# A change to a kernel

A Trainium2 kernel in raw Bass. Each change is traced through the code before it is run; then its result is given, and at the end why.

## The inputs

From the reference program:

~~~python
D_MODEL = 1024
BATCH = 1
SEQ = 1024
DEPTH = 1
N_MIXERS = 2
N_META = 16
CHUNK = 64
FRONT_PAD = CHUNK - N_META
MLSTM_HEADS = 4
MLSTM_DQK = 128
MLSTM_DV = 256
GLA_HEADS = 4
GLA_DK = 128
GLA_DV = 256
GLA_GATE_RANK = 16
GLA_TAU = 16.0
N_GROUPS = 4
EXPERTS_PER_GROUP = 8
N_EXPERTS = N_GROUPS * EXPERTS_PER_GROUP
TOP_K = 2
D_EXPERT = 512
MOE_BLOCK = 128
DEEPNORM_ALPHA = (2.0 * DEPTH) ** 0.25
DEEPNORM_BETA = (8.0 * DEPTH) ** -0.25
LN_EPS = 1e-5
NEG = -1e30
kernel_name = "hybrid_mlstm_gla_hier_moe_deepnorm"
~~~

The reference program's inputs, by name, type and shape:

~~~text
x: float32 [1, 1024, 1024]
meta_tokens: float32 [16, 1024]
l0_w_in: float32 [1024, 3080]
l0_b_gates: float32 [8]
l0_head_norm_w: float32 [1024]
l0_w_out: float32 [1024, 1024]
l0_ln1_g: float32 [1024]
l0_ln1_b: float32 [1024]
l0_w_group: float32 [1024, 4]
l0_b_group: float32 [4]
l0_w_router: float32 [1024, 32]
l0_b_router: float32 [32]
l0_w_gate: float32 [32, 1024, 512]
l0_w_up: float32 [32, 1024, 512]
l0_w_down: float32 [32, 512, 1024]
l0_ln2_g: float32 [1024]
l0_ln2_b: float32 [1024]
l1_w_in: float32 [1024, 3088]
l1_w_gate_up: float32 [16, 512]
l1_b_gate: float32 [512]
l1_head_norm_w: float32 [1024]
l1_w_out: float32 [1024, 1024]
l1_ln1_g: float32 [1024]
l1_ln1_b: float32 [1024]
l1_w_group: float32 [1024, 4]
l1_b_group: float32 [4]
l1_w_router: float32 [1024, 32]
l1_b_router: float32 [32]
l1_w_gate: float32 [32, 1024, 512]
l1_w_up: float32 [32, 1024, 512]
l1_w_down: float32 [32, 512, 1024]
l1_ln2_g: float32 [1024]
l1_ln2_b: float32 [1024]
~~~

## The kernel

This version passes the check below. Parts that the changes do not touch are left out, as marked.

~~~python
import concourse.bass as bass
from concourse import mybir
F32 = mybir.dt.float32
F32R = mybir.dt.float32r
BF16 = mybir.dt.bfloat16
I32 = mybir.dt.int32
U32 = mybir.dt.uint32
ALU = mybir.AluOpType
ACT = mybir.ActivationFunctionType
AX = mybir.AxisListType.X
P = 128
D = 1024
KC = D // P
NMETA = 16
T = 1024
NT = T // P
NG = NT + 1
TA = T + NMETA
# ... lines 19 to 22 left out
ALPHA = 2.0 ** 0.25
EPS = 1e-5
# ... lines 25 to 27 left out
NE = 32
# ... lines 29 to 33 left out
ITEMS = NE + EXTRA
# ... lines 35 to 37 left out
K_TILES = ((0, 3), (3, 6), (6, 8))
# ... lines 39 to 45 left out
def wait(eng, sem, value):
    if isinstance(value, int) and value <= 0:
        return
    eng.wait_ge(sem, value)
def tile_cols(m):
    return slice(NMETA + m * P, NMETA + (m + 1) * P)
def halves(p):
    return slice(p * HALF, (p + 1) * HALF)
def build(nc, hcat, w_in, b_gates, head_norm_w, w_out, ln1_g, ln1_b, w_group, b_group, w_router,
# ... lines 55 to 57 left out
    o_rows = nc.dram_tensor("o_rows", (T, D), F32).ap()
    qk_rows = nc.dram_tensor("qk_rows", (NT, 2, P, H, P), F32).ap()
    h1_dram = nc.dram_tensor("h1_rows", (T, D), F32).ap()
    ys = nc.dram_tensor("expert_rows", (2 * T, D), F32).ap()
# ... lines 62 to 64 left out
    offsets = {}
    def at(name, shape, dt=F32):
        n = 1
        for s in shape[1:]:
            n *= s
        t = nc.alloc_sbuf_tensor_at(name, list(shape), dt, offset=cursor[0])
        offsets[name] = cursor[0]
        cursor[0] += (n * (2 if dt == BF16 else 4) + 31) // 32 * 32
        assert cursor[0] <= nc.sbuf_usable_end, (name, cursor[0])
        return t
    ident = at("ident", [P, P])
# ... lines 76 to 97 left out
    warg = at("warg", [P, NG, H])
    wprev = at("wprev", [P, NG, H])
    bl = at("bl", [H, NG])
    mcar = at("mcar", [H, NG + 1])
    mcl = at("mcl", [H, 2 * NG])
    kTm = at("kTm", [P, H, NMETA])
    bst = at("bst", [P, H, 6])
    bmv = at("bmv", [P, H, 2])
    ep = at("ep", [P, 8, H])
    lst = at("lst", [P, 2, 6])
    lmv = at("lmv", [P, 2, 4])
    lg = at("lg", [P, NT, NL])
    gbc = at("gbc", [P, KC, 2])
    cgb = at("cgb", [P, 2, NL])
    r_iota = at("r_iota", [P, P])
    r_val0 = at("r_val0", [P, 2])
    r_val1 = at("r_val1", [P, NT])
    r_thr = at("r_thr", [P, 8])
    tokrow = at("tokrow", [P, ITEMS], I32)
    dstrow = at("dstrow", [P, ITEMS], I32)
# ... lines 118 to 124 stand in the diff
    frs = at("frs", [P, NT])
    ftmp = at("ftmp", [P, NT])
    slots = cursor[0]
    whi = [at(f"whi{s}", [P, PIECE], F32R) for s in range(2)]
    wlo = [at(f"wlo{s}", [P, PIECE], F32R) for s in range(2)]
    x_at = cursor[0]
    xhi = at("xhi", [P, KC, TA], F32R)
    xlo = at("xlo", [P, KC, TA], F32R)
    work = cursor[0]
    raw = [None, None]
    raw[1] = at("raw1", [P, PIECE])
    raw[0] = at("raw0", [P, PIECE])
    xt_at = cursor[0]
    xt = [at(f"xt{i}", [P, D]) for i in range(2)]
    stage = [at(f"stage{i}", [P, 512]) for i in range(3)]
    gate_at = cursor[0]
    gT = at("gT", [4 * H, NG, P])
    at_ = at("aT", [H, NG, P])
    cm = at("cm", [H, NG, P])
    selpos = at("selpos", [H, H, P])
    cursor[0] = gate_at
    xtm = at("xtm", [NMETA, D])
    cursor[0] = xt_at
    cm_part = [at(f"cm_part{i}", [H, T], BF16) for i in range(3)]
    cursor[0] = offsets["gT"]
    wi = at("wi", [H, T])
    cursor[0] = offsets["aT"]
    wi_part = [at(f"wi_part{i}", [H, T], BF16) for i in range(2)]
    cursor[0] = xt_at + 3 * T * 2
    wi_part.append(at("wi_part2", [H, T], BF16))
    raw_out = [raw[1], nc.alloc_sbuf_tensor_at("raw_out1", [P, PIECE], F32, offset=offsets["wlo1"])]
    cursor[0] = offsets["raw0"]
# ... lines 157 to 163 left out
    assert cursor[0] <= offsets["stage0"]
    cursor[0] = offsets["stage0"]
    g1 = at("g1", [P, D])
    b1 = at("b1", [P, D])
    num = at("num", [P, H, DV + 1])
    osig = [at(f"osig{i}", [P, D]) for i in range(2)]
# ... lines 170 to 173 left out
    def over(t, name, shape, dt=F32):
        return nc.alloc_sbuf_tensor_at(name, list(shape), dt, offset=offsets[t])
    hres = [over(f"qkT{i}", f"hres{i}", [P, D]) for i in range(2)]
    z1 = [over(f"osig{i}", f"z1_{i}", [P, D]) for i in range(2)]
    h1t = [over(f"vext{i}", f"h1t{i}", [P, D]) for i in range(2)]
    h1T = over("cst", "h1T", [P, KC, P])
# ... lines 180 to 184 left out
    cursor[0] = offsets["raw0"]
    xg = [at(f"xg{i}", [P, D]) for i in range(2)]
# ... lines 187 to 192 left out
    yt = [at(f"yt{i}", [P, D]) for i in range(2)]
    tix = [at(f"tix{i}", [P, 1], I32) for i in range(2)]
    dix = [at(f"dix{i}", [P, 1], I32) for i in range(2)]
    cursor[0] = offsets["cm_rows"]
# ... lines 197 to 207 left out
    assert cursor[0] <= offsets["hnw"]
    r_rhsx = [over("r_oh", f"r_rhsx{i}", [P, 2, NT, 2, EXTRA], BF16)[:, i] for i in range(2)]
    cursor[0] = offsets["qsT"]
    r_ohr = [at(f"r_ohr{i}", [P, 2, P], BF16) for i in range(2)]
    r_rhs = [at(f"r_rhs{i}", [P, 2, 2, NE], BF16) for i in range(2)]
    r_junk = at("r_junk", [P, 2, NE])
    r_t1 = at("r_t1", [P, NE])
    r_big = at("r_big", [P, NE])
    r_g4 = at("r_g4", [P, NT, GROUPS])
    r_s = at("r_s", [P, 4, NT])
    cursor[0] = offsets["qsT"]
    r_ohrx = at("r_ohrx", [P, NT, 2, P], BF16)
    cursor[0] = offsets["qsT"]
    r_pr = at("r_pr", [P, NT, 2, NE], BF16)
    r_c8 = at("r_c8", [P, NT, 2, 8])
    assert cursor[0] <= offsets["r_kn"]
    cursor[0] = offsets["yt1"]
    r_cnt = at("r_cnt", [P, NE])
    r_ex8 = at("r_ex8", [P, NE, 8])
    r_e = at("r_e", [1, 3, ITEMS])
    r_cmp = at("r_cmp", [1, EXTRA, NE])
# ... lines 229 to 237 stand in the diff
    N_BANK = (4, 5)
    U_BANK = (6, 7)
    Z_BANK = (0, 1, 4, 5)
    LIST_COLS = slice(0, NE)
    RANK_COLS = slice(64, 64 + NE)
    COUNT_COLS = slice(128, 128 + NE)
    CC_COLS = slice(384, 384 + NL)
    S = {}
    def sem(name):
        if name not in S:
            S[name] = nc.alloc_semaphore(name)
        return S[name]
    first_landed = [sem(f"first_landed{s}") for s in range(4)]
    raw_landed = [sem(f"raw_landed{s}") for s in range(2)]
    out_landed = [sem(f"out_landed{s}") for s in range(2)]
    ex_landed = [[sem(f"ex_landed{k}_{p}") for p in range(2)] for k in range(3)]
    e_hi = [sem(f"e_hi{k}") for k in range(3)]
    e_lo = [sem(f"e_lo{k}") for k in range(3)]
    xt_landed = [sem(f"xt_landed{s}") for s in range(2)]
    stored = [sem(f"stored{s}") for s in range(3)]
    qk_landed = [sem(f"qk_landed{s}") for s in range(2)]
    o_landed = [sem(f"o_landed{s}") for s in range(2)]
    res_landed = [sem(f"res_landed{s}") for s in range(2)]
    h1_stored = [sem(f"h1_stored{s}") for s in range(2)]
    gathered = [sem(f"gathered{s}") for s in range(2)]
# ... lines 263 to 270 stand in the diff
        v_mm v_cp ones_ready kx_mm ks_done ksm_done e_mm ew_done s_mm sw_done b_row_mm qs_done n_mm num_done
        u_mm c_done rs_done nn_done gated_done ot_mm o_hi o_lo y_mm z_done h1_done ht_mm ht_cp lg_mm lg_done
# ... lines 273 to 279 stand in the diff
    down_w = w_down.rearrange("e (p k) n -> e p (k n)", k=FC)
    def piece_src(g):
        return w_in[:, COLS[g] * 512:(COLS[g] + 1) * 512].rearrange("(p k) n -> p k n", k=KC)
    def unit(u):
        if u < Q0:
            return ("o", u // NT, u % NT)
        if u < K0:
            return ("q", (u - Q0) // H, (u - Q0) % H)
        return ("k", (u - K0) // H, (u - K0) % H)
    block = nc.Block()
    block.__enter__()
    VU = [(0, 0), (NT, 0), (0, 1), (NT, 1)] + [(m, q) for m in range(1, NT) for q in range(2)]
    def lo_count(g):
        return 4 + 2 * g
    def units_stored(s, u):
        return 16 * len(range(s, u + 1, 3))
    @block.sync
    def _(sp):
        vec = lambda v, n: v.rearrange("(a n) -> a n", a=1).to_broadcast([n, v.shape[0]])
        def load_piece(g):
# ... lines 300 to 305 left out
        for part in range(4):
            c = slice(part * 1024, (part + 1) * 1024)
# ... lines 308 to 388 left out
        load_expert(0, 0, 2)
        sp.wait_ge(gathered[0], 16)
        load_expert(1, 1, 0)
        sp.wait_ge(N["routed_n"], 1)
        pairs_m1 = sp.value_load(npm1[0:1, 0:1], min_val=NE // 2 - 1, max_val=ITEMS // 2 - 1)
        def expert_of(j):
            return sp.value_load(eidx[0:1, bass.ds(j, 1)], min_val=0, max_val=NE - 1)
        with sp.Fori(0, pairs_m1) as i:
            for par in range(2):
                j = i * 2 + (1 + par)
                e = expert_of(j)
                load_expert(j, e, 1)
                load_expert(i * 2 + (2 + par), expert_of(i * 2 + (2 + par)), 0)
                load_expert(j, e, 2)
        j = pairs_m1 * 2 + 1
        e = expert_of(j)
        load_expert(j, e, 1)
        load_expert(j, e, 2)
        sp.wait_ge(N["g_mm"], pairs_m1 * 4 + 4)
        sp.dma_start(g2, vec(ln2_g, P)).then_inc(N["ln2_in"], 16)
# ... lines 409 to 424 stand in the diff
        g.memset(ident[:], 0.0)
        g.memset(upto[:], 1.0)
        g.memset(selpos[:], 0.0)
        g.memset(sel[:], 0.0)
        g.memset(onesb[:], 1.0)
        g.memset(identb[:], 0.0)
        g.memset(beforeb[:], 1.0)
        g.memset(maskb[:], 0.0)
        pool.drain()
        g.affine_select(out=ident[:], in_=ident[:], compare_op=ALU.not_equal, fill=1.0, base=0, pattern=[[-1, P]], channel_multiplier=1).then_inc(N["consts"], 1)
        g.affine_select(out=identb[:], in_=identb[:], compare_op=ALU.not_equal, fill=1.0, base=0, pattern=[[-1, P]], channel_multiplier=1)
        g.affine_select(out=upto[:], in_=upto[:], compare_op=ALU.is_ge, fill=0.0, base=0, pattern=[[1, P]], channel_multiplier=-1)
        g.affine_select(out=beforeb[:], in_=beforeb[:], compare_op=ALU.is_gt, fill=0.0, base=0, pattern=[[1, P]], channel_multiplier=-1)
        g.affine_select(out=maskb[:], in_=maskb[:], compare_op=ALU.is_ge, fill=NEG, base=0, pattern=[[1, P]], channel_multiplier=-1)
        g.affine_select(out=selpos[:], in_=selpos[:], compare_op=ALU.not_equal, fill=1.0, base=0, pattern=[[-1, H], [0, P]], channel_multiplier=1)
        for i in range(3):
            g.affine_select(out=sel[:], in_=sel[:], compare_op=ALU.not_equal, fill=1.0, base=-H * i, pattern=[[-1, H], [0, P]], channel_multiplier=1)
            pool.drain()
        g.memset(ones[:], 1.0).then_inc(N["consts"], 1)
        g.iota(r_iota[:].bitcast(I32), [[1, P]], base=0, channel_multiplier=0)
# ... lines 445 to 452 left out
        def store(u):
# ... lines 454 to 458 left out
            else:
                t0, t1 = ((0, 4), (4, 8))[a] if kind == "q" else K_TILES[a]
                dst = qk_rows[t0:t1, 0 if kind == "q" else 1, :, b, :].rearrange("n d t -> d n t")
                pool.dma_start(dst, stage[s][:, 0:(t1 - t0) * P].rearrange("d (n t) -> d n t", t=P)).then_inc(stored[s], 16)
# ... lines 463 to 472 left out
        last_token, last_row = pool.to_reg(T - 1), pool.to_reg(2 * T - 1)
        def gather(j, b):
# ... lines 475 to 485 left out
            g.indirect_dma_start(xg[b][:], None, h1_dram[0:T, :], bass.IndirectOffsetOnAxis(rows.bitcast(U32), 0),
                                 bounds_check=last_token, oob_is_err=False).then_inc(gathered[b], 16)
        def scatter(j, b):
            jj = slice(j, j + 1) if isinstance(j, int) else bass.ds(j, 1)
            wait(pool, scattered[b], (j - b) * 8)
            g.tensor_copy(dix[b][:], dstrow[:, jj]).then_inc(dix_ready[b], 2)
            wait(pool, N["y_cp"], j * 2 + 2)
            wait(pool, dix_ready[b], j - b + 2)
            pool.sem_inc(N["pool_passed"], 1)
            g.indirect_dma_start(ys[0:2 * T, :], bass.IndirectOffsetOnAxis(dix[b][:].bitcast(U32), 0), yt[b][:], None,
# ... lines 496 to 514 left out
    def _(act):
        a = nc.scalar
        def hi_count_part(g, part):
            act.wait_ge(raw_landed[g % 2], 16 * (g // 2 + g % 2))
            c = halves(part)
            a.activation(whi[g % 2][:, c], raw[g % 2][:, c], ACT.Copy).then_inc(N["hi_done"], 1)
# ... lines 521 to 523 left out
        def hi_first(part):
            act.wait_ge(first_landed[part], 16)
            c = slice(part * 1024, (part + 1) * 1024)
            a.activation(whi[0][:, c], raw[0][:, c], ACT.Copy).then_inc(N["hi_done"], 1)
        def wo_hi(q, ks_):
            act.wait_ge(out_landed[q], 16)
            act.wait_ge(N["v_mm"], len(VU) - 1 + q)
            for k in ks_:
                c = slice(k * 512, (k + 1) * 512)
                a.activation(whi[q][:, c], raw_out[q][:, c], ACT.Copy, scale=hnw[:, k:k + 1]).then_inc(N["wo_hi"], 1)
        def x_hi(n):
            for q in (2 * n, 2 * n + 1):
                half = q % 2
                act.wait_ge(N["xT_mm"], q + 1)
                a.activation(xhi[:, 4 * half:4 * half + 4, tile_cols(n)], ps[4 + q % 4][:].rearrange("p (k t) -> p k t", k=4), ACT.Copy).then_inc(N["x_hi"], 1)
        def x_hi_meta():
            act.wait_ge(N["xT_mm"], 2 * NT + 1)
            a.activation(xhi[:, :, 0:NMETA], ps[4][:, 0:KC * NMETA].rearrange("p (k t) -> p k t", k=KC), ACT.Copy).then_inc(N["x_hi"], 1)
        def evac(u):
# ... lines 543 to 548 left out
            elif kind == "q":
                a.activation(stage[s][:], ps[s][:], ACT.Copy, scale=QSCALE).then_inc(N["unit_cp"], 1)
            else:
                w = K_SPLIT[grp][1] - K_SPLIT[grp][0]
                m0 = NMETA if grp == 0 else 0
                if grp == 0:
                    a.activation(kTm[:, h, :], ps[s][:, 0:NMETA], ACT.Copy)
                a.activation(stage[s][:, 0:w - m0], ps[s][:, m0:w], ACT.Copy).then_inc(N["unit_cp"], 1)
# ... lines 557 to 561 left out
        a.activation(wg16[:, :, 0:2 * H], wg_raw[:], ACT.Copy).then_inc(N["wg_hi"], 1)
# ... lines 563 to 591 left out
        def v_evac(i):
            m, q = VU[i]
            act.wait_ge(N["v_mm"], i + 1)
            if m == NT:
                act.wait_ge(N["cm_in"], 48)
                act.wait_ge(N["wi_in"], 48)
                a.activation(vext[1][0:NMETA, 2 * q:2 * q + 2, 0:DV], ps[V_BANK[q]][0:NMETA, :].rearrange("p (h d) -> p h d", h=2), ACT.Copy).then_inc(N["v_cp"], 1)
            else:
                wait(act, N["u_mm"], 4 * m if m else 0)
                a.activation(vext[m % 2][:, 2 * q:2 * q + 2, 0:DV], ps[V_BANK[q]][:].rearrange("p (h d) -> p h d", h=2), ACT.Copy).then_inc(N["v_cp"], 1)
        def exps(c):
            act.wait_ge(N["e_mm"], c + 1)
            wait(act, N["n_mm"], 4 * c)
            for h in range(H):
                last = a.activation(ew[:, h, :], ps[F_BANK[0]][:, h * P:(h + 1) * P], ACT.Exp, bias=ga[:, 1 + c, h:h + 1])
            last.then_inc(N["ew_done"], 1)
        def normalise(c):
            act.wait_ge(N["rs_done"], c + 1)
            for h in range(H):
                last = a.activation(num[:, h, 0:DV], num[:, h, 0:DV], ACT.Identity, bias=ep[:, 7, h:h + 1], scale=ep[:, 5, h:h + 1])
            last.then_inc(N["nn_done"], 1)
        def gated_hi(c):
            for q in range(2):
                act.wait_ge(N["ot_mm"], 2 * c + q + 1)
                a.activation(xhi[:, 4 * q:4 * q + 4, tile_cols(c)], ps[U_BANK[q]][:].rearrange("p (k t) -> p k t", k=4), ACT.Copy).then_inc(N["o_hi"], 1)
        def copies(c):
            wait(act, N["gated_done"], c)
            for h in range(H):
                act.wait_ge(N["n_mm"], 4 * c + h + 1)
                a.activation(num[:, h, :], ps[N_BANK[h % 2]][:, 0:DV + 1], ACT.Copy).then_inc(N["num_done"], 1)
        def logit_constants():
            act.wait_ge(N["cc_mm"], 1)
            a.activation(ccs[:], ps[N_BANK[0]][0:2, CC_COLS], ACT.Copy).then_inc(N["cc_cp"], 1)
            for k in range(KC):
                last = a.activation(wgr[:, k, :], wgr[:, k, :], ACT.Copy, scale=gbc[:, k, 0:1])
# ... lines 627 to 654 left out
        def h1_store(i):
            act.wait_ge(N["h1_done"], i + 1)
            act.dma_start(h1_dram[i * P:(i + 1) * P, :], h1t[i % 2][:]).then_inc(h1_stored[i % 2], 16)
        def z_T(i):
            for q in range(2):
# ... lines 660 to 663 left out
                a.activation(h1T[:, 4 * q:4 * q + 4, :], ps[U_BANK[q]][:].rearrange("p (k t) -> p k t", k=4), ACT.Copy).then_inc(N["ht_cp"], 1)
        def hi_expert(j, k, p):
            wait(act, ex_landed[k][p], j * 16 + 16)
            if k == 0:
                wait(act, N["g_mm"], j * 2 + (p - 1))
# ... lines 669 to 672 left out
            a.activation(whi[k][:, halves(p)], raw_e[k][:, halves(p)], ACT.Copy).then_inc(e_hi[k], 1)
        def xg_hi(j, b):
            for q in range(2):
# ... lines 676 to 678 left out
                a.activation(xghi[b][:, 4 * q:4 * q + 4, :].rearrange("p k t -> p (k t)"), ps[q][:], ACT.Copy).then_inc(N["xg_hi"], 1)
        def silu(j):
            wait(act, N["g_mm"], j * 2 + 2)
            wait(act, N["gu_done"], j)
            a.activation(sg[:], ps[2][:], ACT.Silu).then_inc(N["silu_done"], 1)
        def hidden_hi(j):
            wait(act, N["guT_mm"], j + 1)
            wait(act, N["y2_mm"], j * 3)
            a.activation(ghi[:].rearrange("p k t -> p (k t)"), ps[4][:], ACT.Copy).then_inc(N["g_hi"], 1)
        def y_out(j, b, q):
            if q == 0:
                wait(act, scattered[b], (j - b) * 8)
            wait(act, N["y2_mm"], j * 3 + (1 + 2 * q))
            a.activation(yt[b][:, q * 512:(q + 1) * 512], ps[5 + q][:], ACT.Copy).then_inc(N["y_cp"], 1)
        for i in range(NT - 1):
            z_T(i)
            h1_store(i)
        act.wait_ge(N["y_mm"], 2 * NT - 1)
        for p in range(2):
            hi_expert(0, 0, p)
        z_T(NT - 1)
        h1_store(NT - 1)
        for k in (1, 2):
            for p in range(2):
                hi_expert(0, k, p)
        xg_hi(0, 0)
        hi_expert(1, 0, 0)
        xg_hi(1, 1)
        hi_expert(1, 0, 1)
        silu(0)
        act.wait_ge(N["routed_n"], 1)
# ... lines 710 to 726 stand in the diff
            if ahead == 2:
                hi_expert(j + 2, 0, 0)
            if ahead:
                silu(j + 1)
            if ahead == 2:
                hi_expert(j + 2, 0, 1)
# ... lines 733 to 739 stand in the diff
            if ahead:
                hi_expert(j + 1, 2, 1)
        item(0, 0)
        item(1, 1)
        with act.Fori(1, pairs_m1) as i:
            item(i * 2, 0)
# ... lines 746 to 757 stand in the diff
        tt, ts, stt = v.tensor_tensor, v.tensor_scalar, v.scalar_tensor_tensor
# ... lines 759 to 764 stand in the diff
                tt(tmp, y, y, ALU.mult)
                dve.drain()
                stt(tmp, tmp, -0.5, x, ALU.mult, ALU.mult)
                dve.drain()
                stt(y, tmp, 1.5, y, ALU.add, ALU.mult)
                dve.drain()
        def rsqrt_column(y, x, tmp):
            ts(x, x, EPS, None, ALU.add)
            dve.drain()
            ts(y.bitcast(I32), x.bitcast(I32), -0.5, float(0x5F3759DF), ALU.mult, ALU.add)
            ts(x, x, -0.5, None, ALU.mult)
            dve.drain()
            for _ in range(3):
                stt(tmp, y, y, x, ALU.mult, ALU.mult)
                dve.drain()
                stt(y, tmp, 1.5, y, ALU.add, ALU.mult)
                dve.drain()
        def lo(g):
            for part in range(2):
                dve.wait_ge(N["hi_done"], lo_count(g - 1) + part + 1)
                c = halves(part)
                tt(wlo[g % 2][:, c], raw[g % 2][:, c], whi[g % 2][:, c].bitcast(F32), ALU.subtract).then_inc(N["lo_done"], 1)
        def lo_first(part):
            dve.wait_ge(N["hi_done"], part + 1)
            c = slice(part * 1024, (part + 1) * 1024)
            tt(wlo[0][:, c], raw[0][:, c], whi[0][:, c].bitcast(F32), ALU.subtract).then_inc(N["lo_done"], 1)
        def wo_lo(q, ks_):
            for k in ks_:
                dve.wait_ge(N["wo_hi"], KC * q + k + 1)
                c = slice(k * 512, (k + 1) * 512)
                stt(wlo[q][:, c], raw_out[q][:, c], hnw[:, k:k + 1], whi[q][:, c].bitcast(F32), ALU.mult, ALU.subtract).then_inc(N["wo_lo"], 1)
        def x_lo(n):
            for q in (2 * n, 2 * n + 1):
                half = q % 2
                dve.wait_ge(N["x_hi"], q + 1)
                cols = (slice(None), slice(4 * half, 4 * half + 4), tile_cols(n))
                tt(xlo[cols], ps[4 + q % 4][:].rearrange("p (k t) -> p k t", k=4), xhi[cols].bitcast(F32), ALU.subtract).then_inc(N["x_lo"], 1)
# ... lines 802 to 823 left out
        tt(gts[:], rows16[:, :, 0:2 * H], bg[:].unsqueeze(1).to_broadcast([P, NG, 2 * H]), ALU.add)
        dve.drain()
        tt(gts[:], gts[:], rows16[:, :, 2 * H:], ALU.add)
        dve.drain()
        stt(glf[:], gts[:, :, H:2 * H], -1.0, gts[:, :, H:2 * H], ALU.mult, ALU.max).then_inc(N["g_cols"], 1)
        lo(2)
        dve.wait_ge(N["g_logs"], 1)
        ts(gtmp[:], gtmp[:], 1.0, None, ALU.add).then_inc(N["g_cols"], 1)
        dve.wait_ge(N["g_logs"], 2)
        stt(glf[:], gts[:, :, H:2 * H], 0.0, gtmp[:], ALU.min, ALU.subtract).then_inc(N["g_cols"], 1)
# ... lines 834 to 845 left out
        for n in range(NG):
# ... lines 847 to 849 left out
            tt(mcar[:, n + 1:n + 2], bl[:, n:n + 1], cm[:, n, w - 1:w], ALU.add)
# ... lines 851 to 856 left out
        ts(cm_part[0][:], cm_flat, -1.0, None, ALU.mult)
        dve.drain()
        stt(at_[:, 0:NT, :].rearrange("p n t -> p (n t)"), cm_flat, -1.0, cm_part[0][:], ALU.mult, ALU.subtract)
# ... lines 860 to 871 left out
        stt(garg[:, 0, 1:, :], gb[:, 1:, :], -1.0, gcm[:], ALU.mult, ALU.subtract)
# ... lines 873 to 902 left out
        def head_norm(c):
# ... lines 904 to 907 left out
            stt(ep[:, 0, :], den, -1.0, den, ALU.mult, ALU.max)
# ... lines 909 to 920 left out
            rsqrt(ep[:, 6, :], ep[:, 4, :], ep[:, 3, :])
            tt(ep[:, 5, :], ep[:, 6, :], ep[:, 2, :], ALU.mult)
            dve.drain()
            stt(ep[:, 7, :], mean, -1.0, ep[:, 5, :], ALU.mult, ALU.mult).then_inc(N["rs_done"], 1)
# ... lines 925 to 929 left out
        def gated_lo(c):
            for q in range(2):
                dve.wait_ge(N["o_hi"], 2 * c + q + 1)
                cols = (slice(None), slice(4 * q, 4 * q + 4), tile_cols(c))
                tt(xlo[cols], ps[U_BANK[q]][:].rearrange("p (k t) -> p k t", k=4), xhi[cols].bitcast(F32), ALU.subtract).then_inc(N["o_lo"], 1)
        def state(c):
            for h in range(H):
                dve.wait_ge(N["u_mm"], 4 * c + 5 + h)
                stt(cst[:, h, :], cst[:, h, :], wprev[:, 1 + c, h:h + 1], ps[U_BANK[h % 2]][:, 0:DV + 1], ALU.mult, ALU.add).then_inc(N["c_done"], 1)
                if c == NT - 2:
                    wo_lo(0, range(4 + h, 5 + h))
        def residual(i, q):
            s = slice(q * 512, (q + 1) * 512)
# ... lines 943 to 947 left out
            stt(z1[i % 2][:, s], hres[i % 2][:, s], ALPHA, ps[Z_BANK[(2 * i + q) % 4]][:], ALU.mult, ALU.add).then_inc(N["z_done"], 1)
        def norm_sums(i):
# ... lines 950 to 960 left out
            stt(h1t[b][:], z[:], lmv[:, b, 0:1], g1[:], ALU.subtract, ALU.mult)
        def norm_rows(i):
            b = i % 2
            rsqrt_column(lmv[:, b, 2:3], lmv[:, b, 1:2], lmv[:, b, 3:4])
            stt(h1t[b][:], h1t[b][:], lmv[:, b, 2:3], b1[:], ALU.mult, ALU.add).then_inc(N["h1_done"], 1)
# ... lines 966 to 968 left out
        def logit_terms():
# ... lines 970 to 974 left out
            ts(cgb[:, 0, :], cgb[:, 0, :], -1.0, None, ALU.mult)
            tt(cgb[:, 1, :], cgb[:, 1, :], bgr[:], ALU.add)
# ... lines 977 to 979 left out
        def top_two(i):
            b, row = i % 2, lg[:, i, :]
            dve.wait_ge(N["lg_mm"], i + 1)
            stt(row, cgb[:, 0, :], lmv[:, b, 0:1], ps[F_BANK[0]][:, 0:NL], ALU.mult, ALU.add).then_inc(N["lg_done"], 1)
            dve.drain()
            stt(row, row, lmv[:, b, 2:3], cgb[:, 1, :], ALU.mult, ALU.add)
# ... lines 986 to 992 left out
            stt(r_in[:].rearrange("p (g e) -> p g e", g=GROUPS), r_pen[:].unsqueeze(2).to_broadcast([P, GROUPS, PER_GROUP]), NEG,
                row[:, GPAD:].rearrange("p (g e) -> p g e", g=GROUPS), ALU.mult, ALU.add)
# ... lines 995 to 1001 left out
            tt(r_a[:, i, :], r_oh[:, i, 0, :], r_oh[:, i, 1, :], ALU.add).then_inc(N["r_hot"], 1)
            wait(dve, N["list_mm"], i - 1)
            tt(r_rhs[b][:, 0], r_oh[:, i], r_val0[:].unsqueeze(2).to_broadcast([P, 2, NE]), ALU.mult)
            ts(r_rhs[b][:, 1], r_oh[:, i], float(2 * P * i), None, ALU.mult)
            dve.drain()
            tt(r_acum[:, i + 1, :], r_acum[:, i, :], r_a[:, i, :], ALU.add)
        def slots(i):
            dve.wait_ge(N["rk_mm"], i + 1)
            dve.drain()
            for k in range(2):
                stt(r_junk[:, k, :], r_oh[:, i, k, :], 1.0, ps[F_BANK[0]][:, RANK_COLS], ALU.mult, ALU.mult, accum_out=r_rank[:, i, k:k + 1])
# ... lines 1013 to 1016 left out
        def token_rows(bank, cols, at_col):
            n = cols.stop - cols.start
            stt(r_t1[:, 0:n], ps[bank][:, cols], 0.5, r_big[:, 0:n], ALU.is_lt, ALU.mult)
            dve.drain()
            stt(dstrow[:, at_col:at_col + n], ps[bank][:, cols], -1.0, r_t1[:, 0:n], ALU.add, ALU.add)
            dve.drain()
            return ts(tokrow[:, at_col:at_col + n], dstrow[:, at_col:at_col + n], 1, None, ALU.arith_shift_right)
        def item_count():
# ... lines 1025 to 1029 left out
            red(r_ex[:, 0, :], r_ex8[:], ALU.add)
            dve.drain()
            v.tensor_tensor_scan(r_ex[:, 1, :], r_ex[:, 0, :], r_ex[:, 0, :], 0.0, ALU.add, ALU.max)
# ... lines 1033 to 1036 left out
            ts(r_e[:, 2, 0:1], r_ex[0:1, 1, NE - 1:NE], float(NE - 1), None, ALU.add)
            dve.drain()
            red(r_e[:, 1, 0:EXTRA], r_cmp[:], ALU.add)
            v.tensor_copy(npm1[:, 1:2], r_e[:, 2, 0:1])
            dve.drain()
            ts(r_e[:, 0, NE:], r_e[:, 1, 0:EXTRA], float(NE - 1), None, ALU.min)
            ts(npm1[:, 0:1], npm1[:, 1:2], 1, None, ALU.arith_shift_right)
            dve.drain()
            v.tensor_copy(eidx[:], r_e[:, 0, :])
            ts(npm1[:, 2:3], npm1[:, 0:1], -1.0, None, ALU.add).then_inc(N["routed_n"], 1)
        def past_128():
# ... lines 1048 to 1052 left out
            red(flat(r_kn[:, 0]), r_c8[:].rearrange("p n k j -> p (n k) j"), ALU.add)
            red(flat(r_kn[:, 1]), r_pr[:].rearrange("p n k e -> p (n k) e"), ALU.add)
        def past_128_items():
# ... lines 1056 to 1058 left out
            stt(slot, over_c, -float(P), rank, ALU.mult, ALU.add)
            tt(base, base, over_c, ALU.add)
            dve.drain()
            stt(item_x, over_c, 1.0, base, ALU.min, ALU.mult)
            dve.drain()
            tt(r_eq[:].rearrange("p n k j -> p (n k) j"), r_iota[:, 1:EXTRA + 1].unsqueeze(1).to_broadcast([P, 2 * NT, EXTRA]),
               item_x.unsqueeze(2).to_broadcast([P, 2 * NT, EXTRA]), ALU.is_equal)
            dve.drain()
            tt(r_rhsx[0], r_eq[:], r_val0[:].unsqueeze(1).unsqueeze(3).to_broadcast([P, NT, 2, EXTRA]), ALU.mult)
            tt(r_rhsx[1], r_eq[:], r_val1[:].unsqueeze(2).unsqueeze(3).to_broadcast([P, NT, 2, EXTRA]), ALU.mult)
        def past_128_slots():
            slot = r_kn[:, 2].rearrange("p n k -> p (n k)")
            tt(r_ohrx[:].rearrange("p n k s -> p (n k) s"), r_iota[:].unsqueeze(1).to_broadcast([P, 2 * NT, P]), slot.unsqueeze(2).to_broadcast([P, 2 * NT, P]), ALU.is_equal).then_inc(N["rx_done"], 1)
        def rows_past_128():
            dve.wait_ge(N["rx_mm"], 1)
            v.memset(r_big[:], 1e6)
            dve.drain()
            token_rows(U_BANK[1], slice(0, EXTRA), NE).then_inc(N["routed_x"], 1)
        def expert_weights():
            tt(r_g4[:], lg[:, :, 0:GROUPS], r_gv[:, :, 0:1].to_broadcast([P, NT, GROUPS]), ALU.subtract)
            tt(r_s[:, 0, :], r_tv[:, :, 1], r_tv[:, :, 0], ALU.subtract).then_inc(N["w_arg"], 1)
            dve.wait_ge(N["w_exp"], 1)
            red(r_s[:, 2, :], r_g4[:], ALU.add)
            ts(r_s[:, 3, :], r_s[:, 1, :], 1.0, None, ALU.add)
            dve.drain()
            tt(r_s[:, 2, :], r_s[:, 2, :], r_s[:, 3, :], ALU.mult)
            dve.drain()
# ... lines 1086 to 1091 stand in the diff
            weigh(c)
            if c < NT - 1:
                scale_k(c)
            if c == NT - 1:
                wo_lo(1, range(4))
            scale_q(c)
            if c:
                gate_rows(c - 1)
            if c == NT - 1:
                wo_lo(1, range(4, 8))
            if c:
                gated_lo(c - 1)
            if c == NT - 2:
                wo_lo(0, range(4))
            if c < NT - 1:
                state(c)
        head_norm(NT - 1)
        residual(0, 0)
        residual(0, 1)
        gate_rows(NT - 1)
        norm_sums(0)
# ... lines 1113 to 1147 left out
        def xg_lo(j, b):
            for q in range(2):
                wait(dve, N["xg_hi"], j * 2 + (q + 1))
                s = slice(4 * q, 4 * q + 4)
# ... lines 1152 to 1155 left out
            tt(gu[:], sg[:], ps[3][:], ALU.mult).then_inc(N["gu_done"], 1)
        def hidden_lo(j):
            wait(dve, N["g_hi"], j + 1)
            tt(glo[:].rearrange("p k t -> p (k t)"), ps[4][:], ghi[:].rearrange("p k t -> p (k t)").bitcast(F32), ALU.subtract).then_inc(N["g_lo"], 1)
        for k in range(2):
            for p in range(2):
                lo_expert(0, k, p)
        xg_lo(0, 0)
        for p in range(2):
            lo_expert(0, 2, p)
        item_count()
        lo_expert(1, 0, 0)
        xg_lo(1, 1)
        lo_expert(1, 0, 1)
        dve.wait_ge(N["routed_n"], 1)
        pairs_m1 = dve.value_load(npm1[0:1, 0:1], min_val=NE // 2 - 1, max_val=ITEMS // 2 - 1)
        def item(j, b, ahead=2):
            times_up(j)
            if ahead:
                lo_expert(j + 1, 1, 0)
# ... lines 1176 to 1181 stand in the diff
                lo_expert(j + 1, 1, 1)
            if ahead == 2:
                lo_expert(j + 2, 0, 0)
                lo_expert(j + 2, 0, 1)
                xg_lo(j + 2, b)
            if ahead:
                lo_expert(j + 1, 2, 0)
                lo_expert(j + 1, 2, 1)
            if isinstance(j, int) and j < 3:
                (past_128, past_128_items, past_128_slots)[j]()
        for j in range(4):
            item(j, j % 2)
        with dve.Fori(2, pairs_m1) as i:
            item(i * 2, 0)
# ... lines 1196 to 1222 stand in the diff
        def mm3(out, lh, ll, rh, rl, first, last):
            t.matmul(out, lh, rh, start=first, stop=False)
            t.matmul(out, lh, rl, start=False, stop=False)
            return t.matmul(out, ll, rh, start=False, stop=last)
        def chunked(w):
            return w[:].rearrange("p (k n) -> p k n", k=KC)
        def x_T(n):
            pe.wait_ge(xt_landed[n % 2], 16 * (n // 2 + 1))
            xv = xt[n % 2][:].rearrange("p (m k) -> p k m", k=KC)
            for half in range(2):
                q = 2 * n + half
                wait(pe, N["x_lo"], q - 3)
                for k in range(4):
                    last = t.transpose(ps[4 + q % 4][:, k * P:(k + 1) * P], xv[:, 4 * half + k, :], ident[:])
                last.then_inc(N["xT_mm"], 1)
        def x_T_meta():
            pe.wait_ge(N["xm_landed"], 16)
            xv = xtm[:].rearrange("p (m k) -> p k m", k=KC)
            pe.wait_ge(N["x_lo"], 2 * NT - 3)
            for k in range(KC):
                last = t.transpose(ps[4][:, k * NMETA:(k + 1) * NMETA], xv[:, k, :], ident[0:NMETA, 0:NMETA])
# ... lines 1244 to 1253 left out
        def qk_unit(u):
# ... lines 1255 to 1258 left out
            wh, wl, hc = chunked(whi[slot]), chunked(wlo[slot]), slice(h * DQ, (h + 1) * DQ)
# ... lines 1260 to 1273 left out
        def gate_tokens():
            pe.wait_ge(N["grow_cp"], 1)
            for n in range(NG):
                last = t.transpose(ps[6][:, n * 4 * H:(n + 1) * 4 * H], gT[:, n, :], ident[0:4 * H, 0:4 * H])
# ... lines 1278 to 1281 left out
        def a_by_head():
            pe.wait_ge(N["g_cols"], 4)
            for n in range(NT):
                t.transpose(ps[4 + n // 4][0:H, (n % 4) * P:(n % 4 + 1) * P], ga[:, n + 1, :], ident[:])
            t.transpose(ps[3][0:H, 0:NMETA], ga[0:NMETA, 0, :], ident[0:NMETA, 0:NMETA])
# ... lines 1287 to 1290 left out
        def maxima():
            pe.wait_ge(N["m_rows"], 1)
            for n in range(NT):
                t.transpose(ps[6][:, n * H:(n + 1) * H], cm[:, n + 1, :], ident[0:H, 0:H])
# ... lines 1295 to 1332 left out
        def values(i, ks_=range(KC)):
            m, q = VU[i]
            c = slice(0, NMETA) if m == NT else tile_cols(m)
# ... lines 1336 to 1363 left out
        def keys(c):
            pe.wait_ge(N["ew_done"], c + 1)
            for h in range(H):
                last = t.transpose(ps[F_BANK[0]][:, h * DQ:(h + 1) * DQ], qkT[c % 2][:, 1, h, :], ident[:])
# ... lines 1368 to 1375 left out
        def meta_state():
            pe.wait_ge(N["gate_exp"], 1)
            pe.wait_ge(N["unit_cp"], UNITS)
            for h in range(H):
                last = t.transpose(ps[F_BANK[0]][0:NMETA, h * DQ:(h + 1) * DQ], kTm[:, h, :], ident[:])
# ... lines 1381 to 1387 left out
        def attend(c):
            pe.wait_ge(N["qs_done"], c + 1)
            pe.wait_ge(N["v_cp"], VU.index((c, 1)) + 1)
# ... lines 1391 to 1403 left out
        def gated_T(c):
# ... lines 1405 to 1407 left out
            for q in range(2):
                wait(pe, N["o_lo"], 2 * c + q - 1)
                for k in range(4):
                    last = t.transpose(ps[U_BANK[q]][:, k * P:(k + 1) * P], gv[:, 4 * q + k, :], ident[:])
# ... lines 1412 to 1428 left out
        def z_T(i):
# ... lines 1430 to 1433 left out
            for q in range(2):
                for k in range(4):
                    last = t.transpose(ps[U_BANK[q]][:, k * P:(k + 1) * P], zv[:, 4 * q + k, :], ident[:])
# ... lines 1437 to 1531 left out
        def rows_T(j, b):
# ... lines 1533 to 1535 left out
            for q in range(2):
                for k in range(4):
                    last = t.transpose(ps[q][:, k * P:(k + 1) * P], xv[:, 4 * q + k, :], ident[:])
                last.then_inc(N["xgT_mm"], 1)
        def up_or_gate(j, b, k, bank, done, chunks=range(KC)):
            wh = whi[k][:].rearrange("p (k n) -> p k n", k=KC)
            wl = wlo[k][:].rearrange("p (k n) -> p k n", k=KC)
            for kk in chunks:
# ... lines 1544 to 1546 left out
                if kk % 4 == 3:
                    last.then_inc(done, 1)
        def gate_begin(j, b):
            wait(pe, N["xg_lo"], j * 2 + 2)
            wait(pe, N["silu_done"], j)
            up_or_gate(j, b, 0, 2, N["g_mm"], range(0, 3))
        def gate_end(j, b):
            up_or_gate(j, b, 0, 2, N["g_mm"], range(3, KC))
# ... lines 1555 to 1557 left out
        def hidden_T(j):
# ... lines 1559 to 1561 left out
            for k in range(FC):
                last = t.transpose(ps[4][:, k * P:(k + 1) * P], gv[:, k, :], ident[:])
            last.then_inc(N["guT_mm"], 1)
        def down(j):
            wait(pe, N["g_lo"], j + 1)
            wait(pe, N["y_cp"], j * 2)
            wh = whi[2][:].rearrange("p (k n) -> p k n", k=FC)
            wl = wlo[2][:].rearrange("p (k n) -> p k n", k=FC)
            for q in range(2):
                c = slice(q * 512, (q + 1) * 512)
# ... lines 1572 to 1580 left out
                gate_begin(j + 1, 1 - b)
            hidden_T(j)
            if isinstance(j, int) and j == 3:
                list_past_128()
            if ahead:
                gate_end(j + 1, 1 - b)
            if ahead == 2:
                rows_T(j + 2, b)
            down(j)
        pe.wait_ge(N["routed"], 1)
        pe.wait_ge(N["lg_done"], NT)
        rows_T(0, 0)
        gate_begin(0, 0)
        gate_end(0, 0)
        rows_T(1, 1)
        pe.wait_ge(N["routed_n"], 1)
        pairs_m1 = pe.value_load(npm1[0:1, 0:1], min_val=NE // 2 - 1, max_val=ITEMS // 2 - 1)
        for j in range(4):
            item(j, j % 2)
        with pe.Fori(2, pairs_m1) as i:
            item(i * 2, 0)
# ... lines 1602 to 1607 stand in the diff
        "b_router", "w_gate", "w_up", "w_down", "ln2_g", "ln2_b"]
def kernel(x, meta_tokens, **params):
    import numpy as np
    import concourse.bacc as bacc
    from concourse.bass_utils import run_bass_kernel_spmd
    nc = bacc.Bacc("TRN2", target_bir_lowering=False, num_devices=1)
    x = np.asarray(x)
    rows = np.concatenate([np.asarray(meta_tokens), x[0]])
    arrays = {"hcat": rows}
    args = [nc.dram_tensor("hcat", rows.shape, F32, kind="ExternalInput").ap()]
    for name in _INS:
        arrays["l0_" + name] = np.ascontiguousarray(params["l0_" + name])
        args.append(nc.dram_tensor("l0_" + name, arrays["l0_" + name].shape, F32, kind="ExternalInput").ap())
    out = nc.dram_tensor("out", (T, D), F32, kind="ExternalOutput").ap()
    build(nc, *args, out)
    r = run_bass_kernel_spmd(nc, [arrays], core_ids=[0])
    return r.results[0]["out"].reshape(1, T, D)
~~~

## The check

Each version is built for the chip and then run in the instruction-level simulator with its race detector on. The run must end, and the outputs must be finite and agree with the reference within bounds. A version can fail by a data race, a semaphore race, a deadlock, NaN or inf, wrong values, a read of memory that it has not written, or a refusal by the build. The simulator fills memory that was never written with NaN and refuses most reads of bytes that still belong to an earlier tile.

## Change 1, to the kernel above

~~~diff
--- before.py
+++ after.py
@@ -118,7 +118,7 @@
     eidx = at("eidx", [1, ITEMS], I32)
     npm1 = at("npm1", [1, 4], I32)
     wts = at("wts", [P, NT, 2])
-    fsum = at("fsum", [P, NT])
+    fsum = at("fsum", [P, NT, 2])
     fneg = at("fneg", [P, NT])
     fsq = at("fsq", [P, NT])
     fvar = at("fvar", [P, NT])
@@ -229,9 +229,11 @@
     assert cursor[0] <= offsets["tix0"]
     hh = [over(("raw1", "whi0")[n // 4], f"hh{n}", [P, 4, D])[:, n % 4, :] for n in range(NT)]
     yy = [over(("raw_up", "raw_down", "whi1", "wlo1")[n // 2], f"yy{n}", [P, 2, 2, D])[:, n % 2] for n in range(NT)]
-    ln2_gb = over("wlo0", "ln2_gb", [P, 4, D])
+    ln2_gb = over("wlo0", "ln2_gb", [P, 2, D])
     g2, b2 = ln2_gb[:, 0, :], ln2_gb[:, 1, :]
-    PAIR = 2
+    diags = nc.alloc_sbuf_tensor_at("diags", [P, 11, P], F32, offset=offsets["wlo0"] + 2 * D * 4)
+    BY_PE = (1, 3, 4, 6, 7)
+    SUM_BANK = {1: (0, 1), 3: (2, 3), 4: (4, 7), 6: (5, 6), 7: (0, 1)}
     ps = [nc.alloc_psum_tensor(f"bank{i}", [P, 512], F32) for i in range(8)]
     V_BANK = (0, 1)
     F_BANK = (2, 3)
@@ -263,8 +265,7 @@
     tix_ready = [sem(f"tix_ready{s}") for s in range(2)]
     dix_ready = [sem(f"dix_ready{s}") for s in range(2)]
     scattered = [sem(f"scattered{s}") for s in range(2)]
-    y_landed = [sem(f"y_landed{n}") for n in range(NT)]
-    h_landed = [sem(f"h_landed{n}") for n in range(NT)]
+    rows_landed = [sem(f"rows_landed{n}") for n in range(NT)]
     names = """wg_in small_in xm_landed ln1_in consts xT_mm x_hi x_lo wg_hi wg_lo wo_hi wo_lo grow_mm grow_cp
         gtok_mm g_cols g_logs b_mm aT_mm m_rows mb_mm g_arg gate_exp
         wi_arg wi_exp cm_split wi_split cm_in wi_in hi_done lo_done unit_mm unit_cp
@@ -273,7 +274,7 @@
         cc_mm cc_cp cc_out cc_in wg_scaled r_hot rk_mm r_slot list_mm cnt_mm routed routed_n
         rx_done rx_mm routed_x w_arg w_exp pool_passed
         xgT_mm xg_hi xg_lo g_mm silu_done u2_mm gu_done guT_mm g_hi g_lo y2_mm y_cp
-        ln2_in f_scaled f_sum f_sq f_out out_stored""".split()
+        ln2_in f_scaled diag_in f_mm f_sum f_mean f_sq f_out out_stored""".split()
     N = {n: sem(n) for n in names}
     gate_w = w_gate.rearrange("e (p k) n -> e p (k n)", k=KC)
     up_w = w_up.rearrange("e (p k) n -> e p (k n)", k=KC)
@@ -409,16 +410,24 @@
         sp.dma_start(b2, vec(ln2_b, P)).then_inc(N["ln2_in"], 16)
         for n in range(NT):
             t0 = n * P
-            sp.dma_start(hh[n], h1_dram[t0:t0 + P, :]).then_inc(h_landed[n], 16)
+            sp.dma_start(hh[n], h1_dram[t0:t0 + P, :]).then_inc(rows_landed[n], 16)
         for s in range(2):
             sp.wait_ge(scattered[s], pairs_m1 * 16 + 16)
         for n in range(NT):
+            sp.wait_ge(rows_landed[n], 16)
+        for k in range(2):
+            sp.dma_start(yy[0][:, k, :], ys[0:2 * P, :].rearrange("(p a) d -> a p d", a=2)[k]).then_inc(rows_landed[0], 16)
+        for n in range(1, NT):
             t0 = n * P
-            sp.dma_start(yy[n].rearrange("p a d -> p (a d)"), ys[2 * t0:2 * (t0 + P), :].rearrange("(p a) d -> p (a d)", a=2)).then_inc(y_landed[n], 16)
-        for n in range(NT):
+            sp.dma_start(yy[n].rearrange("p a d -> p (a d)"), ys[2 * t0:2 * (t0 + P), :].rearrange("(p a) d -> p (a d)", a=2)).then_inc(rows_landed[n], 16)
+        for n in range(NT - 1):
             sp.wait_ge(N["f_out"], n + 1)
             sp.dma_start(out[n * P:(n + 1) * P, :], yy[n][:, 0, :]).then_inc(N["out_stored"], 16)
-        sp.wait_ge(N["out_stored"], 16 * NT)
+        for q in range(2):
+            sp.wait_ge(N["f_out"], NT + q)
+            c = slice(q * 512, (q + 1) * 512)
+            sp.dma_start(out[T - P:T, c], yy[NT - 1][:, 0, c]).then_inc(N["out_stored"], 16)
+        sp.wait_ge(N["out_stored"], 16 * (NT + 1))
     @block.gpsimd
     def _(pool):
         g = nc.gpsimd
@@ -710,17 +719,16 @@
         pairs_m1 = act.value_load(npm1[0:1, 0:1], min_val=NE // 2 - 1, max_val=ITEMS // 2 - 1)
         def scale_rows(tiles):
             for n in tiles:
-                act.wait_ge(h_landed[n], 16)
+                act.wait_ge(rows_landed[n], 16)
                 a.activation(hh[n], hh[n], ACT.Copy, scale=ALPHA).then_inc(N["f_scaled"], 1)
         def item(j, b, ahead=2):
             if ahead:
                 hi_expert(j + 1, 1, 0)
                 hi_expert(j + 1, 1, 1)
             if not ahead:
-                scale_rows(range(0, 4))
+                scale_rows((0, 2))
             hidden_hi(j)
             if not ahead:
-                scale_rows(range(4, 6))
                 act.wait_ge(N["w_arg"], 1)
                 a.activation(r_g4[:], r_g4[:], ACT.Exp)
                 a.activation(r_s[:, 1, :], r_s[:, 0, :], ACT.Exp).then_inc(N["w_exp"], 1)
@@ -733,7 +741,7 @@
                 xg_hi(j + 2, b)
             y_out(j, b, 0)
             if not ahead:
-                scale_rows(range(6, 8))
+                scale_rows((5,))
             if ahead:
                 hi_expert(j + 1, 2, 0)
             y_out(j, b, 1)
@@ -746,12 +754,26 @@
             item(i * 2 + 1, 1)
         item(pairs_m1 * 2, 0, ahead=1)
         item(pairs_m1 * 2 + 1, 1, ahead=0)
-        def squares(m):
-            for n in range(m, m + PAIR):
-                act.wait_ge(N["f_sum"], m // PAIR + 1)
-                a.activation(yy[n][:, 0, :], hh[n], ACT.Square, bias=fneg[:, n:n + 1], accum_out=fsq[:, n:n + 1]).then_inc(N["f_sq"], 1)
-        for m in range(0, NT, PAIR):
-            squares(m)
+        def squares(n, done):
+            act.wait_ge(N["f_mean"], done)
+            a.activation(yy[n][:, 0, :], hh[n], ACT.Square, bias=fneg[:, n:n + 1], accum_out=fsq[:, n:n + 1]).then_inc(N["f_sq"], 1)
+        def sums_out(n):
+            for q in range(2):
+                act.wait_ge(N["f_mm"], 2 * BY_PE.index(n) + q + 1)
+                a.activation(hh[n][:, q * 512:(q + 1) * 512], ps[SUM_BANK[n][q]][:], ACT.Copy, accum_out=fsum[:, n, q:q + 1]).then_inc(N["f_sum"], 1)
+        squares(0, 1)
+        sums_out(1)
+        squares(2, 2)
+        squares(1, 3)
+        sums_out(3)
+        squares(3, 4)
+        squares(5, 5)
+        sums_out(4)
+        squares(4, 6)
+        sums_out(6)
+        squares(6, 7)
+        sums_out(7)
+        squares(7, 8)
     @block.vector
     def _(dve):
         v = nc.vector
@@ -759,6 +781,8 @@
         def rsqrt(y, x, tmp):
             ts(x, x, EPS, None, ALU.add)
             dve.drain()
+            newton_rsqrt(y, x, tmp)
+        def newton_rsqrt(y, x, tmp):
             ts(y.bitcast(I32), x.bitcast(I32), -0.5, float(0x5F3759DF), ALU.mult, ALU.add)
             dve.drain()
             for _ in range(3):
@@ -1086,6 +1110,14 @@
             v.reciprocal(wts[:, :, 0], r_s[:, 2, :])
             dve.drain()
             tt(wts[:, :, 1], wts[:, :, 0], r_s[:, 1, :], ALU.mult)
+        def weight_diagonals(j):
+            dve.drain()
+            dve.wait_ge(N["g_mm"], j * 2 + 2)
+            ts(diags[:, 0, :], ident[:], ALPHA, None, ALU.mult)
+            for i, n in enumerate(BY_PE):
+                for k in range(2):
+                    last = ts(diags[:, 1 + 2 * i + k, :], ident[:], wts[:, n, k:k + 1], None, ALU.mult)
+            last.then_inc(N["diag_in"], 1)
         for c in range(NT):
             if c:
                 head_norm(c - 1)
@@ -1176,6 +1208,7 @@
             hidden_lo(j)
             if not ahead:
                 expert_weights()
+                weight_diagonals(j)
             if isinstance(j, int) and j == 3:
                 rows_past_128()
             if ahead:
@@ -1196,27 +1229,56 @@
             item(i * 2 + 1, 1)
         item(pairs_m1 * 2, 0, ahead=1)
         item(pairs_m1 * 2 + 1, 1, ahead=0)
-        for m in range(0, NT, PAIR):
-            pair = slice(m, m + PAIR)
-            for n in range(m, m + PAIR):
-                dve.wait_ge(N["f_scaled"], n + 1)
-                dve.wait_ge(y_landed[n], 16)
-                stt(hh[n], yy[n][:, 0, :], wts[:, n, 0:1], hh[n], ALU.mult, ALU.add)
-            dve.drain()
-            for n in range(m, m + PAIR):
-                stt(hh[n], yy[n][:, 1, :], wts[:, n, 1:2], hh[n], ALU.mult, ALU.add, accum_out=fsum[:, n:n + 1])
-            dve.drain()
-            ts(fneg[:, pair], fsum[:, pair], -1.0 / D, None, ALU.mult).then_inc(N["f_sum"], 1)
-            dve.drain()
-            for n in range(m, m + PAIR):
-                dve.wait_ge(N["ln2_in"], 32)
-                stt(yy[n][:, 1, :], hh[n], fneg[:, n:n + 1], g2, ALU.add, ALU.mult)
-            dve.wait_ge(N["f_sq"], m + PAIR)
-            ts(fvar[:, pair], fsq[:, pair], 1.0 / D, None, ALU.mult)
-            dve.drain()
-            rsqrt(frs[:, pair], fvar[:, pair], ftmp[:, pair])
-            for n in range(m, m + PAIR):
-                stt(yy[n][:, 0, :], yy[n][:, 1, :], frs[:, n:n + 1], b2, ALU.mult, ALU.add).then_inc(N["f_out"], 1)
+        def expert_sum(n):
+            dve.wait_ge(N["f_scaled"], (0, 2, 5).index(n) + 1)
+            dve.wait_ge(rows_landed[n], 32)
+            stt(hh[n], yy[n][:, 0, :], wts[:, n, 0:1], hh[n], ALU.mult, ALU.add)
+            dve.drain()
+            dve.wait_ge(rows_landed[n], 32 + 16 * (n == 0))
+            stt(hh[n], yy[n][:, 1, :], wts[:, n, 1:2], hh[n], ALU.mult, ALU.add, accum_out=fsum[:, n, 0:1])
+            dve.drain()
+            ts(fneg[:, n:n + 1], fsum[:, n, 0:1], -1.0 / D, None, ALU.mult).then_inc(N["f_mean"], 1)
+        def mean_by_pe(n):
+            dve.wait_ge(N["f_sum"], 2 * BY_PE.index(n) + 2)
+            ts(fneg[:, n:n + 1], fsum[:, n, 0:1], fsum[:, n, 1:2], -1.0 / D, ALU.add, ALU.mult).then_inc(N["f_mean"], 1)
+        def centred(n):
+            dve.drain()
+            stt(yy[n][:, 1, :], hh[n], fneg[:, n:n + 1], g2, ALU.add, ALU.mult)
+        def spread(m):
+            cols = slice(m, m + 4)
+            dve.wait_ge(N["f_sq"], m + 4)
+            ts(fvar[:, cols], fsq[:, cols], 1.0 / D, EPS, ALU.mult, ALU.add)
+            dve.drain()
+            newton_rsqrt(frs[:, cols], fvar[:, cols], ftmp[:, cols])
+        def final(n, c=slice(0, D)):
+            stt(yy[n][:, 0, c], yy[n][:, 1, c], frs[:, n:n + 1], b2[:, c], ALU.mult, ALU.add).then_inc(N["f_out"], 1)
+        dve.wait_ge(N["ln2_in"], 32)
+        expert_sum(0)
+        centred(0)
+        expert_sum(2)
+        mean_by_pe(1)
+        centred(2)
+        centred(1)
+        mean_by_pe(3)
+        centred(3)
+        expert_sum(5)
+        spread(0)
+        final(0)
+        final(1)
+        mean_by_pe(4)
+        centred(4)
+        centred(5)
+        final(2)
+        final(3)
+        mean_by_pe(6)
+        centred(6)
+        mean_by_pe(7)
+        centred(7)
+        spread(4)
+        for n in range(4, NT - 1):
+            final(n)
+        for q in range(2):
+            final(NT - 1, slice(q * 512, (q + 1) * 512))
     @block.tensor
     def _(pe):
         t = nc.tensor
@@ -1602,6 +1664,29 @@
             item(i * 2 + 1, 1)
         item(pairs_m1 * 2, 0, ahead=1)
         item(pairs_m1 * 2 + 1, 1, ahead=0)
+        def residual_in(n):
+            pe.wait_ge(rows_landed[n], 16)
+            for q in range(2):
+                t.matmul(ps[SUM_BANK[n][q]][:], diags[:, 0, :], hh[n][:, q * 512:(q + 1) * 512], start=True, stop=False)
+        def experts_in(n):
+            pe.wait_ge(rows_landed[n], 32)
+            for q in range(2):
+                for k in range(2):
+                    last = t.matmul(ps[SUM_BANK[n][q]][:], diags[:, 1 + 2 * BY_PE.index(n) + k, :], yy[n][:, k, q * 512:(q + 1) * 512], start=False, stop=k == 1)
+                last.then_inc(N["f_mm"], 1)
+        pe.wait_ge(N["diag_in"], 1)
+        residual_in(1)
+        residual_in(3)
+        residual_in(4)
+        pe.wait_ge(N["y_cp"], pairs_m1 * 4 + 4)
+        residual_in(6)
+        experts_in(1)
+        experts_in(3)
+        pe.wait_ge(N["f_sum"], 2)
+        residual_in(7)
+        experts_in(4)
+        experts_in(6)
+        experts_in(7)
     block.__exit__(None, None, None)
     dma_ok.__exit__(None, None, None)
 _INS = ["w_in", "b_gates", "head_norm_w", "w_out", "ln1_g", "ln1_b", "w_group", "b_group", "w_router",
~~~

### Trace

1. Hunks in order.
 - `fsum` grows from [P, NT] to [P, NT, 2], 32 bytes per partition.
 - `ln2_gb` shrinks to [P, 2, D]. `diags` [P, 11, P] is placed 8192 bytes into `wlo0`. `BY_PE`, `SUM_BANK` appear and `PAIR` goes.
 - `y_landed` and `h_landed` are merged into `rows_landed[n]`.
 - New semaphores are `diag_in`, `f_mm`, `f_mean`.
 - Sync: a wait on all h1 rows, tile 0 loaded as two DMAs, the last output stored in two halves.
 - ACT: `scale_rows` for tiles 0, 2, 5 only; then `squares` and `sums_out`.
 - DVE: `rsqrt` split in two, `weight_diagonals` added, the tail rewritten.
 - PE: `residual_in` and `experts_in` on banks 0 to 7.

2. Does `diags` fit, and is `wlo0` free? The bytes are 8192 + 11*128*4 = 13824. The gate weights in that slot have KC*512 fp32 columns, 16384 bytes, and the old `ln2_gb` [P, 4, D] covered the same 16384. `g2`, `b2` end at 8192, so the two do not overlap. The last reader of `wlo[0]` is the gate matmul of the last item j = 2*pairs_m1+1. `dve.wait_ge(N["g_mm"], j * 2 + 2)` equals pairs_m1*4+4, the value that sync waits for before `g2`. `wts` comes from `expert_weights`, and `dve.drain()` opens `weight_diagonals`. This closes.

3. Are the matmul operands legal and written? `diags[:, 0, :]` is 128 x 128 fp32, and the moving operand is 512 fp32 columns, one bank. Diagonals number 1+2*i+k, at most 10, all below 11. The same index is used on PE. The ten weight diagonals and the ALPHA one are written before `diag_in` is raised. PE waits for it.

4. Are the banks free? Banks 0 and 1 held `rows_T` results, drained by `xg_hi` and `xg_lo`. Bank 2 is read by `silu`, bank 3 by `gu`, bank 4 by `hidden_hi` and `hidden_lo`, all ahead of `diag_in` in the chain. Bank 7 was last used by the list past 128, which DVE read in item 3. Banks 5 and 6 are read by `y_out`; PE waits for `y_cp` at pairs_m1*4+4, both halves of the last item, before `residual_in(6)`. Tile 7 reuses banks 0, 1: `pe.wait_ge(N["f_sum"], 2)` means both halves of tile 1 were copied out. Each bank sees one `start=True`, then two matmuls adding to it. No two groups are open in one bank.

5. Counts of `f_mm` and `f_sum`. PE issues experts in the order 1, 3, 4, 6, 7, giving 2, 4, 6, 8, 10. ACT waits for 2*index+q+1 in that order. Could `sums_out(n)` overwrite `hh[n]` while `residual_in(n)` reads it? The first `f_mm` of the tile comes from a matmul issued after both residual matmuls, and the Trainium skill's TensorE page says matmuls complete in program order. Closed.

6. `f_mean` values on DVE: tile 0 gives 1, 2 gives 2, 1 gives 3, 3 gives 4, 5 gives 5, 4 gives 6, 6 gives 7, 7 gives 8. ACT uses exactly those: `squares(0, 1)`, `squares(2, 2)`, `squares(1, 3)`, `squares(3, 4)`, `squares(5, 5)`, `squares(4, 6)`, `squares(6, 7)`, `squares(7, 8)`. The first four squares are tiles {0, 1, 2, 3}, so `spread(0)` waiting for 4 is right, and `spread(4)` waits for 8.

7. Is there a cycle? `mean_by_pe(1)` needs `sums_out(1)`, behind `squares(0, 1)`, already enabled. `mean_by_pe(3)` needs `squares(1, 3)`, enabled by `mean_by_pe(1)`. `spread(0)` needs `squares(3, 4)`, enabled before it. `mean_by_pe(4)` needs `squares(5, 5)`, enabled by `expert_sum(5)`. `mean_by_pe(7)` needs `squares(6, 7)`, enabled just before. PE's wait for `f_sum` 2 needs only `experts_in(1)`, issued earlier. No cycle.

8. Same-engine reads on DVE. `expert_sum` drains between its two sums and before `fneg`; `centred` drains first; `spread` drains before `newton_rsqrt`, whose loop ends on a drain. EPS is added in `spread`, so splitting `rsqrt` loses nothing, and head norm still adds it. Overwrites of `yy[n]` by `squares` and `centred` follow `f_mean` or `f_sum`, after its readers. `final` follows the squares of its group. Values: ALPHA*h + w0*y0 + w1*y1 on both routes, and on the PE route the mean is the sum of two halves times -1/D.

9. Outputs: `f_out` rises to 7 for tiles 0 to 6, then 8 and 9 for the halves. Sync waits for n+1, then NT+q. Stores number 7+2 = 9, and 16*(NT+1) = 144. `f_scaled` order 0, 2, 5 matches the index in `expert_sum`.

10. `rows_landed[n]` for n from 1 to 7. The h1 load adds 16. Sync then does `sp.wait_ge(rows_landed[n], 16)` for every n before any expert-row load. The next 16 come from one DMA, so 32 means both rows are in. A wait for 16 can only be met by the h1 load. Sound.

11. `rows_landed[0]`: after 16, sync issues
 `for k in range(2): sp.dma_start(yy[0][:, k, :], ...).then_inc(rows_landed[0], 16)`
 with no wait between the two. The total is 48. DVE does `dve.wait_ge(rows_landed[n], 32)` and reads `yy[0][:, 0, :]`, then waits 32 + 16 = 48 and reads the k = 1 row. Does 32 prove that k = 0 landed? Only if all sixteen increments of k = 0 precede any of k = 1. Both are 128-partition copies, each spread over 16 DMA engines that add one each. The Trainium skill's DMA page says completion is not FIFO per issuing engine, and warns that with two in-flight DMAs on one semaphore a wait for the first's count can pass early because the second supplies part of it. For example, 10 increments of k = 0 and 6 of k = 1 give 32 with part of `yy[0][:, 0, :]` not yet written.

12. Does anything else order the read of step 11? Sync's `scattered` waits precede both DMAs. DVE's `f_scaled` wait covers only the h1 row, and `ln2_in` covers g2 and b2. The 48 wait comes after the first read. So nothing closes it: the wait for 32 can be met by increments of either DMA. The second read, at 48, is sound.

13. Weighing. Banks, counts, overlays and the three-engine order all hold. The one fault is the intermediate wait on `rows_landed[0]` with two DMAs in flight, present on every run because both are always issued back to back. It would leave an unordered read of `yy[0][:, 0, :]` too, but its cause and first sign is the ambiguous wait. The forecast is a semaphore race reported at the wait for 32 in `expert_sum(0)`.

Verdict before the run: it fails with a semaphore race (chance of passing: 10 in 100).

### Result

The version failed with a semaphore race.

~~~text
SemaphoreRace: DVE (I-3412) waits for semaphore $141 rows_landed0 >= 32, which can be met by SP (I-588) (incremented it to 32) and also by SP (I-589) (incremented it to 48): on hardware the wait may pass after either.
~~~

## Trying a fix

Step 11 found it: I-588 and I-589 are the k = 0 and k = 1 loads of tile 0, and I-3412 is the wait for 32 in `expert_sum(0)`. The k = 1 load needs its own semaphore, which keeps both loads in flight together.

~~~diff
--- before.py
+++ after.py
@@ -275,5 +275,5 @@
         rx_done rx_mm routed_x w_arg w_exp pool_passed
         xgT_mm xg_hi xg_lo g_mm silu_done u2_mm gu_done guT_mm g_hi g_lo y2_mm y_cp
-        ln2_in f_scaled diag_in f_mm f_sum f_mean f_sq f_out out_stored""".split()
+        ln2_in f_scaled diag_in f_mm f_sum f_mean f_sq f_out out_stored second_landed""".split()
     N = {n: sem(n) for n in names}
     gate_w = w_gate.rearrange("e (p k) n -> e p (k n)", k=KC)
@@ -417,5 +417,5 @@
             sp.wait_ge(rows_landed[n], 16)
         for k in range(2):
-            sp.dma_start(yy[0][:, k, :], ys[0:2 * P, :].rearrange("(p a) d -> a p d", a=2)[k]).then_inc(rows_landed[0], 16)
+            sp.dma_start(yy[0][:, k, :], ys[0:2 * P, :].rearrange("(p a) d -> a p d", a=2)[k]).then_inc((rows_landed[0], N["second_landed"])[k], 16)
         for n in range(1, NT):
             t0 = n * P
@@ -1235,5 +1235,6 @@
             stt(hh[n], yy[n][:, 0, :], wts[:, n, 0:1], hh[n], ALU.mult, ALU.add)
             dve.drain()
-            dve.wait_ge(rows_landed[n], 32 + 16 * (n == 0))
+            if n == 0:
+                dve.wait_ge(N["second_landed"], 16)
             stt(hh[n], yy[n][:, 1, :], wts[:, n, 1:2], hh[n], ALU.mult, ALU.add, accum_out=fsum[:, n, 0:1])
             dve.drain()
~~~

Now `rows_landed[0]` ends at 32, its last 16 from k = 0 alone, and `second_landed` reaches 16 only through k = 1. Tiles 2 and 5 keep their wait for 32. One semaphore is added, while the change had removed sixteen and added eleven, so the count stays below the passing kernel's. No wait for 48 remains. A second fault hidden by the first is the main risk; the recounted banks and overlays show none. Chance of passing: 88 in 100.

The patched version passed the check.

The run confirms that the fault is gone and that none behind it fails the check; the patched version was not run on a chip. The patch cures the fault: each row of tile 0 now has a count that only its own load completes. It gives up one more semaphore, but neither the split nor the overlap. "No wait for 48 remains" holds for `rows_landed`; `act.wait_ge(N["cm_in"], 48)` stays.

## Why change 1 failed

The deciding rule is from the Trainium skill's DMA page: a semaphore shared by two DMAs in flight counts engine completions of both, so a wait meant for the first can pass early unless the second's increments are ordered after that wait or after the first's increments. Before the change, one DMA brought both rows of a tile and `y_landed[n]` counted nothing else. A chip would be exposed too: that page reports stale partitions observed on trn2 from this pattern. Whether this kernel gives wrong output there was not run.

The trace in hindsight. The forecast was right, and by the real cause. Steps 11 and 12 decided it, and both hold.

One sentence of step 4 is false: "Each bank sees one `start=True`" holds for banks 2 to 7, but banks 0 and 1 see two in the new tail, one in `residual_in(1)` and one in `residual_in(7)`. The claim holds for each accumulation group, and the wait for `f_sum` at 2 keeps the two groups apart, so the step's conclusion stands.

The sentence of step 7 that PE's wait for `f_sum` 2 "needs only `experts_in(1)`" is false too: `sums_out(1)` stands behind `squares(0, 1)` on ACT, which needs `f_mean` 1 from `expert_sum(0)`. Neither needs PE's later work, so there is still no cycle. In step 8 the sum times -1/D is the negated mean, which is what `fneg` holds; the code uses it with that sign.

The result settles what step 13 weighed, whether a semaphore race or an unordered read is reported first. The patched version, otherwise unchanged, passed, so the check found no fault in the banks, counts and overlays of steps 2 to 10; that settles nothing about a chip. The claims in step 4 that banks 0 to 3 and 7 were free rested partly on left-out lines.

To carry over. When several DMAs raise one semaphore, as when a load is split so that a consumer can start on the first half, a wait below the full total is sound only if each increment that it does not count is ordered after the wait or after the increments that it counts. A wait for the full total, or a semaphore for each DMA, needs no such order.
